# A change to a kernel

A Trainium2 kernel in raw Bass. Each change is traced through the code before it is run; then its result is given, and at the end why.

## The inputs

From the reference program:

~~~python
D_MODEL = 1024
BATCH = 1
SEQ = 512
DEPTH = 2
GRID_W = 64
CTX_LEN = 256
N_MIXERS = 2
N_ATT = (DEPTH + 1) // 2
N_RWKV = DEPTH // 2
HEAD_DIM = 64
ATT_Q_HEADS = D_MODEL // HEAD_DIM
ATT_KV_HEADS = ATT_Q_HEADS // 4
ATT_GROUP = ATT_Q_HEADS // ATT_KV_HEADS
WINDOW = 128
BLOCK = 128
ROPE_BASE = 10000.0
RWKV_HEADS = D_MODEL // HEAD_DIM
DECAY_LORA = 64
ICLR_LORA = 64
GATE_LORA = 128
D_FF = 4 * D_MODEL
NORM_EPS = 1e-6
GN_EPS = 64e-5
NEG_INF = -1e30
F32 = jnp.float32
PLE_DIM = 256
N_EVEN = (DEPTH + 1) // 2
N_ODD = DEPTH // 2
DA_HEADS = 4
DA_HEAD_DIM = 64
DA_V_DIM = 2 * DA_HEAD_DIM
DA_QK_WIDTH = DA_HEADS * 2 * DA_HEAD_DIM
DA_WIDTH = DA_HEADS * DA_V_DIM
HG_HEADS = 4
HG_KDIM = 128
HG_VDIM = 128
HG_KWIDTH = HG_HEADS * HG_KDIM
HG_WIDTH = HG_HEADS * HG_VDIM
HG_CHUNK = 64
DL_HEADS = 16
DL_HEAD_DIM = D_MODEL // DL_HEADS
DL_PAIRS = ((128, 1), (512, 4), (2048, 16))
FFN_DIM = 4 * D_MODEL
ROPE_THETA = 500000.0
ROT_DIM = 64 // 4
ALPHA = (2 * DEPTH) ** 0.25
def setup_inputs(seed=0):
    out = dict(first_inputs(seed))
    for name, value in second_inputs(seed + 1).items():
        if name != "x":
            out[name + "_2"] = value
    return out
def setup_inputs(seed=0):
    import zlib
    import numpy as np
    out = dict(_drawn_inputs(seed))
    spreads = {}
    factors = {'ada_b': 2.792,
     'att_q_gain': 8.0,
     'att_k_gain': 8.0,
     'att_sink': 8.0,
     'rwkv_w1': 5.484,
     'rwkv_w2': 5.829,
     'rwkv_gn_g': 3.213,
     'rwkv_gn_b': 46.947,
     'da_lambda_2': 5.601,
     'da_subln_g_2': 64.0,
     'hg_lb_logits_2': 26.859,
     'hg_norm_g_2': 64.0,
     'ple_norm_g_2': 4.297,
     'ln1_g_2': 4.101,
     'ln1_b_2': 4.279,
     'ln2_g_2': 4.182,
     'ln2_b_2': 4.528}
    for name, (base, spread) in spreads.items():
        noise = np.random.default_rng([zlib.crc32(name.encode()), seed]).standard_normal(out[name].shape)
        drawn = base * np.exp(spread * noise) if base else spread * noise
        out[name] = jnp.asarray(drawn.astype(out[name].dtype))
    for name, factor in factors.items():
        out[name] = (out[name] * factor).astype(out[name].dtype)
    return out
~~~

## The kernel

This version passes the check below. Parts that the changes do not touch are left out, as marked.

~~~python
from contextlib import ExitStack
import numpy as np
import concourse.bass as bass
from concourse import mybir
P = 128
F32 = mybir.dt.float32
F32R = mybir.dt.float32r
ALU = mybir.AluOpType
ACT = mybir.ActivationFunctionType
AX = mybir.AxisListType
MUL, ADD, SUB, MAX, MIN = ALU.mult, ALU.add, ALU.subtract, ALU.max, ALU.min
T = 512
TC = 256
TT = T + TC
# ... lines 15 to 23 left out
    at = 0
# ... lines 25 to 35 left out
class Sig:
# ... lines 37 to 39 left out
    def up(self, *key, by=1):
        self.n += by
        assert not self.final or self.value[key] == self.n, (self.name, key)
        self.value[key] = self.n
        return self.sem, by
    def at(self, *key):
        assert not self.final or key in self.value, (self.name, key)
        return self.sem, self.value.get(key, 1)
# ... lines 48 to 51 left out
    def also(self, *key):
        self.value[key] = self.n
# ... lines 54 to 98 left out
    for p, (_, stage, kc) in enumerate(PANELS):
# ... lines 100 to 110 left out
UNITS, PUNITS, FIRST = _units()
def program(nc, ins, out_d, scratch):
    ctx = ExitStack()
    uid = [0]
    def alloc(stack, shape, dt=F32, name="t"):
        uid[0] += 1
        return stack.enter_context(nc.sbuf_tensor(f"{name}{uid[0]}", shape, dt))
    sigs = []
    def sig(name):
        sigs.append(Sig(ctx, nc, name))
        return sigs[-1]
    def after(e, *done):
        for s in done:
            e.wait_ge(*s.all())
    B = [ctx.enter_context(nc.psum_tensor(f"ps{i}", [P, 512], F32)) for i in range(8)]
# ... lines 126 to 129 left out
    SPLIT0 = (alloc(ctx, [P, 8, P], F32R, "whi"), alloc(ctx, [P, 8, P], F32R, "wlo"))
# ... lines 131 to 137 left out
    SPLIT = {}
    def split_buffers(stage, st, n=2):
        SPLIT[stage] = [SPLIT0] + [(alloc(st, [P, 8, P], F32R, "whi"), alloc(st, [P, 8, P], F32R, "wlo"))
                                   for _ in range(n)]
# ... lines 142 to 167 left out
    def act_hi(e, u):
        p, kc, m, _, held, _ = UNITS[u]
        w = RW[p % RING][:, :].rearrange("p (k n) -> p k n", k=kc)[:, :, m * P:m * P + P]
        if m == 0:
            e.wait_ge(*w_in[p % RING].at(p))
        if held is not None:
            e.wait_ge(*unit_done[PANELS[UNITS[held][0]][1]].at("unit", held))
        e.activation(unit(u)[0][:, 0:kc, :], w, ACT.Copy).then_inc(*w_hi.up(u))
    def dve_lo(e, u):
        p, kc, m, _, _, _ = UNITS[u]
        w = RW[p % RING][:, :].rearrange("p (k n) -> p k n", k=kc)[:, :, m * P:m * P + P]
        hi, lo = unit(u)
        e.wait_ge(*w_hi.at(u))
        e.tensor_tensor(lo[:, 0:kc, :], w, hi[:, 0:kc, :].bitcast(F32), SUB).then_inc(*w_lo.up(u))
    def pe_tile(e, u, out, x):
        kc = UNITS[u][1]
        hi, lo = unit(u)
        e.wait_ge(*w_lo.at(u))
        for k in range(kc):
            xh, xl = x(k)
            e.matmul(out, hi[:, k, :], xh, start=k == 0, stop=False)
            e.matmul(out, lo[:, k, :], xh, start=False, stop=False)
            last = e.matmul(out, hi[:, k, :], xl, start=False, stop=k == kc - 1)
        return last
    c_in, v_in, x_in, r_in, cs_in = sig("cst_in"), sig("vec_in"), sig("x_in"), sig("ctx_in"), sig("tables0_in")
    sc_ac, sc_dv = sig("silu_exp"), sig("silu_dve")
    stS = ExitStack()
    SG = alloc(stS, [P, 2, T], name="sg")
    stC = ExitStack()
    CR = alloc(stC, [P, 8, TC], name="ctx")
# ... lines 198 to 208 stand in the diff
        e.dma_start(VEC[:, :], ins["vec"]).then_inc(*v_in.up("vec", by=16))
        e.dma_start(X[:, :, :], ins["xT"].rearrange("p (k t) -> p k t", k=8)).then_inc(*x_in.up("x", by=16))
        e.dma_start(CR[:, :, :], ins["ctxT"].rearrange("p (k t) -> p k t", k=8)).then_inc(*r_in.up("ctx", by=16))
        e.dma_start(CS[:, :, :], ins["cs0"].rearrange("p (a t) -> p a t", a=2)).then_inc(*cs_in.up("cs", by=16))
# ... lines 213 to 230 left out
    ad_mm, ad_tr, ad_ac, ad_dv = sig("ada_row_mm"), sig("ada_tr"), sig("ada_row"), sig("ada_add")
# ... lines 232 to 253 left out
    def ada_row(e, n):
# ... lines 255 to 257 left out
        e.activation(AROW[n % 2][:, :], ada_bank(n)[0:2, 0:256], ACT.Copy).then_inc(*ad_ac.up(n))
# ... lines 259 to 270 left out
            e.wait_ge(*ad_dv.at("one", l, which))
            e.tensor_tensor(m, m, vec(f"n{which + 1}{l}", 0, 8).unsqueeze(2).broadcast_to([P, 8, 2]),
                            MUL).then_inc(*ad_dv.up("mod", l, which))
    class Norm:
# ... lines 275 to 281 stand in the diff
            self.moved = [x for x in order if x[0] > 0]
        def sums(self, s):
            o, n, _ = self.segs[s]
            return self.A[:, o:o + n]
        def tile_act(self, e, i, ready):
# ... lines 287 to 290 left out
            else:
                j = self.moved.index((k, s))
                q = self.Q[j % 4][:, 0:self.segs[s][1]]
                if j > 3:
                    e.wait_ge(*self.dv.at("sum", *self.moved[j - 4]))
            e.activation(q, self.src(k, self.segs[s]), ACT.Square).then_inc(*self.ac.up("sq", k, s))
        def tile_dve(self, e, i, ready):
# ... lines 298 to 301 left out
            e.wait_ge(*self.ac.at("sq", k, s))
            if k > 1:
                e.wait_ge(*self.dv.at("sum", k - 1, s))
            e.tensor_tensor(self.sums(s), self.sums(s), self.Q[j % 4][:, 0:self.segs[s][1]],
                            ADD).then_inc(*self.dv.up("sum", k, s))
        def total(self, e, s):
            e.wait_ge(*self.dv.at("sum", 7, s))
# ... lines 309 to 317 left out
        def act_step(self, e, i):
# ... lines 319 to 324 left out
            if i > 0:
# ... lines 326 to 328 left out
                e.activation(self.hi[:, k, o:o + n], self.Q[(i - 1) % 4][:, 0:n],
                             ACT.Copy).then_inc(*self.ac.up("hi", s, k))
        def dve_step(self, e, i):
            if i < len(self.steps):
                s, k = self.steps[i]
                if k == 0:
                    e.wait_ge(*self.ac.at("r", s))
                if i < 4:
                    e.wait_ge(*self.dv.at("sum", *self.moved[-1]))
                else:
                    e.wait_ge(*self.dv.at("lo", *self.steps[i - 4]))
                n = self.segs[s][1]
                e.tensor_tensor(self.Q[i % 4][:, 0:n], self.src(k, self.segs[s]), self.sums(s),
                                MUL).then_inc(*self.dv.up("mul", s, k))
            if i > 1:
                s, k = self.steps[i - 2]
                o, n, _ = self.segs[s]
                e.wait_ge(*self.ac.at("hi", s, k))
                e.tensor_tensor(self.lo[:, k, o:o + n], self.Q[(i - 2) % 4][:, 0:n], self.hi[:, k, o:o + n].bitcast(F32),
                                SUB).then_inc(*self.dv.up("lo", s, k))
        def parts(self, e, s, x):
            def part(k):
                e.wait_ge(*self.dv.at("lo", s, k))
# ... lines 352 to 366 stand in the diff
    QTILES = [(0, 0), (1, 0), (0, 1), (1, 1)] + [(m, s) for m in range(2, 10) for s in range(2)]
    QNEXT = {0: 2, 3: 3, **{2 * m: m + 2 for m in range(2, 10)}}
    VTILES = [(m, s) for m in range(2) for s in range(2)]
    def qk_dst(t):
        m, s = QTILES[t]
        o, n, _ = BOTH[s]
        return QT[:, m, o:o + n] if m < 8 else KT[:, m - 8, o:o + n]
    def qk_gain(t):
        return vec("qg") if QTILES[t][0] < 8 else vec("kg")
    def hsrc(hi, lo, sg):
        return lambda k: (hi[:, k, sg[0]:sg[0] + sg[1]], lo[:, k, sg[0]:sg[0] + sg[1]])
    def ada0_pe(e):
# ... lines 379 to 382 left out
        n0.total(e, 0)
        n0.total(e, 1)
        ada_tr(e, 7)
    def ada0_act(e):
        for n in range(8):
            if n == 7:
                act_hi(e, QU)
# ... lines 390 to 421 left out
    def qkv_pe(e):
        def norm(t):
            n = BOTH[QTILES[t][1]][1]
            e.wait_ge(*qk_ac.at("sq", t))
            if t > 1:
                e.wait_ge(*qk_ac.at("ln", t - 2))
            e.matmul(B[4 + t % 2][:, 0:n], BONES, SQ[t % 2][:, 0:n], start=True, stop=True).then_inc(*qk_mm.up("norm", t))
        def rope(t):
            if QTILES[t][1] == 1:
                return
            e.wait_ge(*qk_dv.at("gain", t))
            if t > 0:
                e.wait_ge(*qk_dv.at("sin", max(x for x in range(t) if QTILES[x][1] == 0)))
            e.matmul(B[6][:, :], PERM[0], QR[t % 2][:, :], start=True, stop=True).then_inc(*qk_mm.up("rope", t))
        for t, (m, s) in enumerate(QTILES):
# ... lines 437 to 439 left out
            pe_tile(e, QU + m, B[t % 4][:, 0:BOTH[s][1]], x if m else n0.parts(e, s, x)).then_inc(
# ... lines 441 to 456 left out
    def qkv_vtr(e, t):
        e.wait_ge(*qk_ac.at("vcopy", t))
        if t > 0:
            e.wait_ge(*qk_dv.at("v", t - 1))
        else:
            e.wait_ge(*qk_ac.at("ln", 19))
        for b in range(BOTH[VTILES[t][1]][1] // P):
            i = e.transpose(B[4][:, b * P:b * P + P], VTMP[t % 2][:, b * P:b * P + P], ID)
# ... lines 465 to 467 left out
    def qkv_act(e):
        def norm(t):
            n = BOTH[QTILES[t][1]][1]
            r = RR[t % 2][:, 0:n]
            e.wait_ge(*qk_mm.at("norm", t))
            if t > 1:
                e.wait_ge(*qk_dv.at("gain", t - 2))
# ... lines 475 to 477 left out
        for t, (m, s) in enumerate(QTILES):
            n = BOTH[s][1]
            q, sq = QR[t % 2][:, 0:n], SQ[t % 2][:, 0:n]
            if t in QNEXT:
                act_hi(e, QU + QNEXT[t])
# ... lines 483 to 488 stand in the diff
                    e.wait_ge(*qk_mm.at("rope", t - 2))
            e.activation(q, B[t % 4][:, 0:n], ACT.Copy).then_inc(*qk_ac.up("copy", t))
            e.wait_ge(*qk_ac.at("copy", t))
            e.activation(sq, q, ACT.Square).then_inc(*qk_ac.up("sq", t))
        norm(19)
        for t, (m, s) in enumerate(VTILES):
            n = BOTH[s][1]
            e.wait_ge(*qk_mm.at(*(("unit", QU + 10 + m) if s else ("vtile", t))))
# ... lines 497 to 502 stand in the diff
            n = BOTH[s][1]
            q, d = QR[t % 2][:, 0:n], qk_dst(t)
            e.wait_ge(*qk_ac.at("r", t))
            i = e.scalar_tensor_tensor(out=d if s else q, in0=q, scalar=qk_gain(t), in1=RR[t % 2][:, 0:n], op0=MUL, op1=MUL)
            i.then_inc(*qk_dv.up("gain", t))
            if s:
                qk_dv.also("out", t)
        def rope(t):
            if QTILES[t][1] == 1:
                return
            q, sq, d = QR[t % 2][:, :], SQ[t % 2][:, :], qk_dst(t)
            e.wait_ge(*qk_dv.at("gain", t))
            e.tensor_tensor(d, q, CS[:, 0, :], MUL).then_inc(*qk_dv.up("cos", t))
            e.wait_ge(*qk_mm.at("rope", t))
            e.tensor_tensor(sq, B[6][:, :], CS[:, 1, :], MUL).then_inc(*qk_dv.up("sin", t))
            e.wait_ge(*qk_dv.at("sin", t))
            e.tensor_tensor(d, d, sq, ADD).then_inc(*qk_dv.up("out", t))
        e.wait_ge(*cs_in.all())
        for t, (m, s) in enumerate(QTILES):
            if t in QNEXT:
                dve_lo(e, QU + QNEXT[t])
# ... lines 524 to 526 left out
                rope(t - 2)
        gain(19)
        rope(18)
        for t, (m, s) in enumerate(VTILES):
            o, n, _ = BOTH[s]
# ... lines 532 to 549 stand in the diff
    ABASE = [sum(len(x) for x in ATILES[:n]) for n in range(NAU)]
    AWIN = {ABASE[n] + j: ATILES[n][j][2] < 4 for n in range(NAU) for j in range(len(ATILES[n]))}
    TBASE = [sum(len(AUNITS[x][2]) for x in range(n)) for n in range(NAU)]
    def att_score_read(e, t):
        if t >= 0:
            e.wait_ge(*(at_dv if AWIN[t] else at_ac).at("score", t))
# ... lines 556 to 567 stand in the diff
            e.wait_ge(*at_dv.at("prob", n, 3))
            nb = len(blocks)
            for j in range(nb + 2):
                if j < nb:
                    t = TBASE[n] + j
                    if t > 1:
                        e.wait_ge(*at_ac.at("pt", t - 2))
                    for i in range(4):
                        x = e.transpose(B[4 + t % 2][:, i * P:i * P + P], S4[n % 3][:, i, j * P:j * P + P], ID)
                    x.then_inc(*at_mm.up("tr", t))
# ... lines 578 to 587 stand in the diff
        for n in range(NAU + 2):
            if 0 < n < 17:
                ada_tr(e, 7 + n)
            if n < NAU:
                scores(n)
# ... lines 593 to 596 left out
    def att_act(e):
        def scores(n):
            for j, (i, i0, b0, cnt) in enumerate(ATILES[n]):
# ... lines 600 to 602 left out
                e.wait_ge(*at_mm.at("score", t))
                if n > 2:
                    e.wait_ge(*at_mm.at("s4", n - 3))
                e.activation(S4[n % 3][:, i, i0 * P:(i0 + cnt) * P], B[t % 4][:, 0:cnt * P], ACT.Copy,
                             scale=0.125).then_inc(*at_ac.up("score", t))
        def soft(n):
            nb, s, sm = len(AUNITS[n][2]), S4[n % 3], NSM[:, n % 3, :, :]
            e.wait_ge(*at_dv.at("neg", n))
            for i in range(4):
                e.activation(s[:, i, 0:nb * P], s[:, i, 0:nb * P], ACT.Exp, bias=sm[:, i, 1:2],
                             accum_out=sm[:, i, 2:3]).then_inc(*at_ac.up("exp", n, i))
            e.wait_ge(*at_dv.at("es", n))
            e.activation(sm[:, :, 3], sm[:, :, 3], ACT.Exp).then_inc(*at_ac.up("es", n))
        def out(n):
# ... lines 617 to 635 stand in the diff
            nb, s, sm = len(blocks), S4[n % 3], NSM[:, n % 3, :, :]
            for j, (i, i0, b0, cnt) in enumerate(ATILES[n]):
                t = ABASE[n] + j
                if not AWIN[t]:
                    continue
                e.wait_ge(*at_mm.at("score", t))
                if n > 2:
                    e.wait_ge(*at_mm.at("s4", n - 3))
                e.scalar_tensor_tensor(out=s[:, i, i0 * P:(i0 + cnt) * P], in0=B[t % 4][:, 0:cnt * P], scalar=0.125,
                                       in1=WM[:, mask:mask + cnt, :].rearrange("p a b -> p (a b)"), op0=MUL,
                                       op1=ADD).then_inc(*at_dv.up("score", t))
                at_dv.also("scores", n)
            if nw:
                e.wait_ge(*at_dv.at("scores", n))
            e.wait_ge(*at_ac.at("score", ABASE[n] + len(ATILES[n]) - 1))
            e.tensor_reduce(sm[:, :, 0], s[:, :, 0:nb * P], AX.X, MAX).then_inc(*at_dv.up("max", n))
            sk = VCOLS["sink"][0] + 4 * g
            e.wait_ge(*at_dv.at("max", n))
            e.tensor_tensor(sm[:, :, 1], sm[:, :, 0], VEC[:, sk:sk + 4], MAX).then_inc(*at_dv.up("smax", n))
            e.wait_ge(*at_dv.at("smax", n))
            e.tensor_scalar(sm[:, :, 1], sm[:, :, 1], -1.0, None, MUL).then_inc(*at_dv.up("neg", n))
        def soft(n):
            g, nb, s, sm = AUNITS[n][0], len(AUNITS[n][2]), S4[n % 3], NSM[:, n % 3, :, :]
            sk = VCOLS["sink"][0] + 4 * g
            e.wait_ge(*at_dv.at("neg", n))
            e.tensor_tensor(sm[:, :, 3], sm[:, :, 1], VEC[:, sk:sk + 4], ADD).then_inc(*at_dv.up("es", n))
            e.wait_ge(*at_ac.at("es", n))
            e.tensor_tensor(sm[:, :, 2], sm[:, :, 2], sm[:, :, 3], ADD).then_inc(*at_dv.up("den", n))
            e.wait_ge(*at_dv.at("den", n))
            e.reciprocal(sm[:, :, 2], sm[:, :, 2]).then_inc(*at_dv.up("rden", n))
            e.wait_ge(*at_dv.at("rden", n))
            for i in range(4):
                e.tensor_scalar(s[:, i, 0:nb * P], s[:, i, 0:nb * P], sm[:, i, 2:3], None,
# ... lines 669 to 690 stand in the diff
    class Proj:
        def __init__(self, u0, mm, ac, dv, src, segs, add, tail, then, ready=None):
            self.ready = ready
            self.u0, self.mm, self.ac, self.dv, self.src, self.segs, self.add = u0, mm, ac, dv, src, segs, add
# ... lines 695 to 713 left out
        def act(self, e):
            ns = len(self.segs)
            for m in range(9):
                if m < 6:
                    act_hi(e, self.u0 + m + 2)
                if m == 7:
                    for u in self.then:
                        act_hi(e, u)
# ... lines 722 to 724 left out
        def dve(self, e):
            ns = len(self.segs)
            for m in range(8):
                if m < 6:
                    dve_lo(e, self.u0 + m + 2)
                if m == 7:
                    for u in self.then:
                        dve_lo(e, u)
# ... lines 733 to 739 left out
    def gated(layer, part):
        def add(e, m, sg, b):
            d = res(m, sg)
            return e.scalar_tensor_tensor(out=d, in0=b, scalar=ADA[:, layer, part, m, sg[2]:sg[2] + 1], in1=d,
# ... lines 744 to 766 stand in the diff
            self.norm, self.tail, self.then, self.bank_read = norm, tail, then, bank_read
            self.stage, self.src, self.segs, self.gate, self.alpha, self.tick = stage, src, segs, gate, alpha, tick
            self.mm, self.ac, self.dv = sig(stage + "_mm"), sig(stage + "_act"), sig(stage + "_dve")
            unit_done[stage] = self.mm
            n_all = sum(s[1] for s in segs)
            self.HH, self.HL = HH, HL
            self.HD = [(alloc(st, [P, 4, n_all], F32R, "dh"), alloc(st, [P, 4, n_all], F32R, "dl")) for _ in range(2)]
            self.R = [alloc(st, [P, T], name="relu") for _ in range(2)]
            self.u0 = FIRST[stage]
# ... lines 776 to 783 left out
            for x in order:
                self.tiles.append(x + (f,))
# ... lines 786 to 799 left out
        def pe(self, e):
            for t, (kind, q, m, s, u, f) in enumerate(self.tiles):
# ... lines 802 to 809 left out
                else:
                    x = hsrc(*self.HD[q % 2], self.segs[s])
                    if m == 0 and s == 0:
                        e.wait_ge(*self.dv.at("slice", q))
# ... lines 814 to 818 left out
        def act(self, e):
            for t, (kind, q, m, s, u, f) in enumerate(self.tiles):
# ... lines 821 to 827 left out
                    self.tail.tile_act(e, t - 1 - self.end, self.dv.at("add", t - 1))
                if kind == "f":
                    r = self.R[f % 2][:, 0:n]
                    e.wait_ge(*self.mm.at(*self.key(t)))
                    if f > 1:
                        e.wait_ge(*self.dv.at("lo", f - 2))
                    e.activation(r, B[t % 6][:, 0:n], ACT.Relu).then_inc(*self.ac.up("relu", f))
                    e.wait_ge(*self.dv.at("sq", f))
                    if q > 1 and m == 0:
                        e.wait_ge(*self.mm.at("slice", q - 2))
                    e.activation(self.HD[q % 2][0][:, m, o:o + n], r, ACT.Copy).then_inc(*self.ac.up("hi", f))
# ... lines 839 to 841 left out
                self.tail.tile_act(e, t - self.end, self.dv.at("add", t))
        def dve(self, e):
            for t, (kind, q, m, s, u, f) in enumerate(self.tiles):
# ... lines 845 to 852 left out
                    self.tail.tile_dve(e, t - 1 - self.end, self.dv.at("add", t - 1))
                if kind == "f":
# ... lines 855 to 857 left out
                    e.tensor_tensor(r, r, r, MUL).then_inc(*self.dv.up("sq", f))
                    e.wait_ge(*self.ac.at("hi", f))
                    e.tensor_tensor(dl[:, m, o:o + n], r, dh[:, m, o:o + n].bitcast(F32),
                                    SUB).then_inc(*self.dv.up("lo", f))
# ... lines 862 to 875 left out
                self.tail.tile_dve(e, t - self.end, self.dv.at("add", t))
# ... lines 877 to 891 left out
    n1.hi, n1.lo = HH0, HL0
# ... lines 893 to 953 left out
        o, n, _ = sg
        return FE[o // CH:(o + n) // CH, :, idx, m, :].rearrange("c p t -> p c t")
    def ft_key(g, i, s):
        segs, u = MIXES[g][1], FU + MIXES[g][3] + i
# ... lines 958 to 966 left out
    def feat_pe(e):
        after(e, mlp0.dv)
        for s, sg in enumerate(BOTH):
            o, n, c = sg
            for k in range(8):
                e.wait_ge(*fn_ac.at("sq", s, k))
                e.matmul(B[s][:, 0:n], ONES, H[:, k, o:o + n], start=k == 0, stop=k == 7).then_inc(*fn_mm.up(s, k))
        def tile(g, i, s):
# ... lines 975 to 980 left out
            hi, lo = unit(u)
# ... lines 982 to 1046 left out
    def feat_act(e):
        after(e, mlp0.mm, mlp0.dv, ad_dv)
        for s, sg in enumerate(BOTH):
            o, n, c = sg
            for k in range(8):
                e.activation(H[:, k, o:o + n], res(k, sg), ACT.Square).then_inc(*fn_ac.up("sq", s, k))
# ... lines 1053 to 1067 left out
        def mix(g):
            mu, segs, nu, u0 = MIXES[g]
            a, z = segs[0][0], segs[-1][0] + segs[-1][1]
            for k in range(8):
# ... lines 1072 to 1074 left out
                e.activation(XMH[:, k, a:z], MX[k % 2][:, a:z], ACT.Copy).then_inc(*ft_ac.up("mix", g, k))
# ... lines 1076 to 1085 left out
        for s, (o, n, c) in enumerate(BOTH):
            e.wait_ge(*ft_mm.at(*ft_key(1, 0, s)))
            e.activation(LR[1][:, o:o + n], B[ft_bank(1, 0, s)][0:64, 0:n], ACT.Copy).then_inc(*ft_ac.up("evac", 1, 0, s))
        nexthi(1, 0)
        mix(2)
        for i in range(2):
            e.wait_ge(*ft_mm.at(*ft_key(2, i, 0)))
            e.activation(SG[:, i, :], B[ft_bank(2, i, 0)][:, :], ACT.Sigmoid).then_inc(*ft_ac.up("evac", 2, i, 0))
# ... lines 1094 to 1097 left out
        e.activation(A2[:, :], RW[p % RING][0:64, 1024:2048], ACT.Copy).then_inc(*ft_ac.up("a2"))
        for h in range(2):
            e.activation(TM[10 + h], RW[p % RING][:, h * T:h * T + T], ACT.Copy).then_inc(*ft_ac.up("w2", h))
        mix(3)
        e.wait_ge(*ft_dv.at("nb"))
        for i in range(8):
            e.wait_ge(*ft_mm.at(*ft_key(3, i, 0)))
            e.activation(BS[:, i, :], B[ft_bank(3, i, 0)][:, :], ACT.Copy).then_inc(*ft_ac.up("evac", 3, i, 0))
# ... lines 1106 to 1443 left out
    def blocks(t):
        return t.rearrange("d a p n -> (d a p) n")[:, 0:16 * CH].rearrange("p (i t) -> p i t", t=CH)[:, :, 0:16]
    def heads(t, d, par):
# ... lines 1447 to 1449 left out
        for seg, d, i, _ in SEGS:
# ... lines 1451 to 1938 left out
                    e.tensor_tensor(a0[:, :], a0[:, :], a[:, :], ADD).then_inc(*rd_dv.up("sum", n))
                    e.wait_ge(*rd_ac.at("hi", m))
                    e.tensor_tensor(RL[:, m, :], a0[:, :], RH[:, m, :].bitcast(F32), SUB).then_inc(*rd_dv.up("lo", m))
# ... lines 1942 to 2047 left out
    class Ffn:
        def __init__(self, l, dv):
            self.l, self.before, self.tail, self.then = l, dv, None, ()
            st = ExitStack()
# ... lines 2052 to 2054 left out
            Q = [alloc(st, [P, T], name="lq") for _ in range(3)]
            A, M, R = [alloc(st, [P, T], name="l" + x) for x in "amr"]
# ... lines 2057 to 2228 left out
    AAS = [[alloc(stE, [P, CH], name="aa") for _ in range(2)] for _ in range(2)]
# ... lines 2230 to 2256 left out
    DUNITS = [(h, qb) for qb in range(4) for h in range(4)]
# ... lines 2258 to 2272 left out
    def even_pe(e):
# ... lines 2274 to 2292 left out
        def scores(n):
            h, qb = DUNITS[n]
# ... lines 2295 to 2302 left out
        def out(n):
            h, qb = DUNITS[n]
# ... lines 2305 to 2337 left out
        def head(h, s):
            x_ = h % 2
            QP, KP, QO, KS = HW[x_]
            def intra(c):
                A, b = AAS[x_][c // 2 % 2], hbank(h, "a", c)
# ... lines 2343 to 2383 left out
    def even_act(e):
# ... lines 2385 to 2403 left out
        def soft(n):
            S, sm, nk = S2[n % 3], NS2[:, n % 3, :, :], DUNITS[n][1] * P + P
            e.wait_ge(*da_dv.at("neg", n))
            for c in range(2):
                e.activation(S[:, c, 0:nk], S[:, c, 0:nk], ACT.Exp, bias=sm[:, 1, c:c + 1],
                             accum_out=sm[:, 2, c:c + 1]).then_inc(*da_ac.up("exp", n, c))
        def out(n):
            qb = DUNITS[n][1]
# ... lines 2412 to 2497 left out
    def even_dve(e):
# ... lines 2499 to 2527 left out
        def scores(n):
            h, qb = DUNITS[n]
# ... lines 2530 to 2543 left out
        def soft(n):
            S, sm, nk = S2[n % 3], NS2[:, n % 3, :, :], DUNITS[n][1] * P + P
            e.wait_ge(*da_ac.at("exp", n, 1))
            e.reciprocal(sm[:, 2, 0:2], sm[:, 2, 0:2]).then_inc(*da_dv.up("rden", n))
            e.wait_ge(*da_dv.at("rden", n))
            e.tensor_tensor(sm[:, 2, 1:2], sm[:, 2, 1:2], SM[:, 4:5], MUL).then_inc(*da_dv.up("lden", n))
            e.wait_ge(*da_dv.at("lden", n))
            e.tensor_scalar(S[:, 0, 0:nk], S[:, 0, 0:nk], sm[:, 2, 0:1], None, MUL).then_inc(*da_dv.up("p0", n))
            e.wait_ge(*da_dv.at("p0", n))
            e.scalar_tensor_tensor(out=S[:, 0, 0:nk], in0=S[:, 1, 0:nk], scalar=sm[:, 2, 1:2], in1=S[:, 0, 0:nk],
                                   op0=MUL, op1=ADD).then_inc(*da_dv.up("prob", n))
        def out(n):
            h, qb = DUNITS[n]
# ... lines 2557 to 2576 left out
        e.tensor_tensor(L3[:, 1, :], lb2[:, 0, :], L3[:, 0, :], SUB).then_inc(*ev_dv.up("lba"))
        e.tensor_tensor(L3[:, 2, :], lb2[:, 1, :], L3[:, 0, :], SUB).then_inc(*ev_dv.up("lb1"))
# ... lines 2579 to 2587 left out
        for t in range(12, 28):
            dve_lo(e, EU + t + 2)
            m, bk = t % 4, B[t % 4]
            if t < 16 or t >= 24:
                e.wait_ge(*ev_ac.at("sig", t))
# ... lines 2593 to 2608 left out
        def head(h, s):
# ... lines 2610 to 2613 left out
            def intra(c):
                A, bk = AAS[x][c // 2 % 2], hbank(h, "a", c)
# ... lines 2616 to 2621 left out
                e.copy_predicated(A[r0:r0 + hf, 0:CH], MU[r0:r0 + hf, 0:CH], bk[r0:r0 + hf, 0:CH]).then_inc(
# ... lines 2623 to 2625 left out
            if s == 0:
# ... lines 2627 to 2631 left out
                e.tensor_tensor(c3(QP[:, :]), bc, bc[:, :, CH // 2 - 1:CH // 2].broadcast_to([P, 8, CH]),
                                SUB).then_inc(*hg_dv.up("qp", h))
                e.tensor_tensor(c3(KS[:, :]), bc[:, :, CH - 1:CH].broadcast_to([P, 8, CH]), bc,
                                SUB).then_inc(*hg_dv.up("ks", h))
# ... lines 2636 to 2667 left out
        for k in range(8):
            e.wait_ge(*ev_ac.at("hi", k))
            e.tensor_tensor(EXL[:, k, :], EOM[:, k, :], EXH[:, k, :].bitcast(F32), SUB).then_inc(*ev_dv.up("lo", k))
# ... lines 2671 to 2693 left out
    LUNITS = [(g, qb) for g in range(4) for qb in range(4)]
# ... lines 2695 to 2714 left out
    def odd_pe(e):
# ... lines 2716 to 2731 left out
        def scores(n, half):
            g, qb = LUNITS[n]
# ... lines 2734 to 2737 left out
            for i in (2 * half, 2 * half + 1):
                rows = slice(64 * (i % 2), 64 * (i % 2) + 64)
                if 4 * n + i > 1:
                    e.wait_ge(*dl_dv.at("score", (4 * n + i - 2) // 4, (i - 2) % 4))
                e.matmul(B[i % 2][:, 0:nk], Q8[g % 2][rows, i // 2, qb * P:qb * P + P], K8[g % 2][rows, i // 2, 0:nk],
                         start=True, stop=True).then_inc(*dl_mm.up("score", n, i))
        def out(n):
            g, qb = LUNITS[n]
# ... lines 2746 to 2750 left out
            for b in range(qb + 1):
                t = LBASE[n] + b
                if t > 1:
                    e.wait_ge(*dl_ac.at("pt", t - 2))
# ... lines 2755 to 2760 left out
            e.wait_ge(*dl_ac.at("pt", LBASE[n] + qb))
# ... lines 2762 to 2780 left out
    def odd_act(e):
        e.preload_act_table_set(LN_EXP)
        after(e, ffn0.mm, ffn0.dv)
        e.dma_start(OCS[:, :, :], ins["cs1"].rearrange("p (a t) -> p a t", a=2)).then_inc(*od_in.up("cs", by=16))
        e.dma_start(OMK[:, :, :], ins["mk"].rearrange("p (a t) -> p a t", a=4)).then_inc(*od_in.up("mk", by=16))
        act_hi(e, OU + 1)
        def tile(t):
# ... lines 2788 to 2793 left out
            e.activation(dst[:, :], B[5 + t % 2][:, :], ACT.Copy).then_inc(*od_ac.up("tile", t))
            act_hi(e, OU + t + 2)
        def soft(n):
            S, sm, nk = D4[n % 3], DNS[:, n % 3, :, :], LUNITS[n][1] * P + P
            e.wait_ge(*dl_dv.at("neg", n))
            for c in range(4):
                e.activation(S[:, c, 0:nk], S[:, c, 0:nk], ACT.Exp, bias=sm[:, 1, c:c + 1],
                             accum_out=sm[:, 2, c:c + 1]).then_inc(*dl_ac.up("exp", n, c))
        def out(n):
            g, qb = LUNITS[n]
            for b in range(qb + 1):
# ... lines 2805 to 2808 left out
                e.activation(DP[n % 2][:, b, :], B[2 + t % 2][:, :], ACT.Copy).then_inc(*dl_ac.up("pt", t))
            e.wait_ge(*dl_mm.at("o", n))
            e.activation(OOM[:, 2 * g:2 * g + 2, qb * P:qb * P + P], B[4][:, 0:256].rearrange(
                "p (a b) -> p a b", b=P), ACT.Copy).then_inc(*dl_ac.up("o", n))
        def high(k):
            e.activation(OXH[:, k, :], OOM[:, k, :], ACT.Copy).then_inc(*od_ac.up("hi", k))
# ... lines 2815 to 2831 left out
        e.wait_ge(*od_dv.at("lo", 7))
        ffn1.load(e)
        pj_odo.act(e)
    def odd_dve(e):
        dve_lo(e, OU + 1)
        e.wait_ge(*od_in.all())
        def turn(t):
# ... lines 2839 to 2847 left out
            if g > 1:
                e.wait_ge(*dl_mm.at("score", 4 * g - 5, 3))
# ... lines 2850 to 2853 left out
        def scores(n):
            qb = LUNITS[n][1]
# ... lines 2856 to 2859 left out
            for i in range(4):
                e.wait_ge(*dl_mm.at("score", n, i))
                e.scalar_tensor_tensor(out=S[:, i, 0:nk], in0=B[i % 2][:, 0:nk], scalar=0.125,
                                       in1=OMK[:, 3 - qb:4, :].rearrange("p a b -> p (a b)"), op0=MUL,
                                       op1=ADD).then_inc(*dl_dv.up("score", n, i))
            e.wait_ge(*dl_dv.at("score", n, 3))
# ... lines 2866 to 2868 left out
        def soft(n):
            S, sm, nk = D4[n % 3], DNS[:, n % 3, :, :], LUNITS[n][1] * P + P
            e.wait_ge(*dl_ac.at("exp", n, 3))
            e.reciprocal(sm[:, 2, :], sm[:, 2, :]).then_inc(*dl_dv.up("rden", n))
            e.wait_ge(*dl_dv.at("rden", n))
            for i in range(4):
                e.tensor_scalar(S[:, i, 0:nk], S[:, i, 0:nk], sm[:, 2, i:i + 1], None, MUL).then_inc(
                    *dl_dv.up("prob", n, i))
        def low(k):
            e.wait_ge(*od_ac.at("hi", k))
            e.tensor_tensor(OXL[:, k, :], OOM[:, k, :], OXH[:, k, :].bitcast(F32), SUB).then_inc(*od_dv.up("lo", k))
# ... lines 2880 to 2926 left out
    def vector_program(e):
# ... lines 2928 to 2930 left out
        att_dve(e)
# ... lines 2932 to 2935 left out
        read_dve(e)
        mlp1_dve(e)
        even_dve(e)
        ffn0.dve(e)
# ... lines 2940 to 2945 stand in the diff
    def sync_program(e):
        sp_panels(e, PIDX["loraB"])
        feat_sp(e)
        scan_sp(e)
# ... lines 2950 to 2954 left out
        after(e, o_out)
# ... lines 2956 to 3145 left out
        "at": nc.dram_tensor("s_at", (8, P, TT), dt, kind="Internal").ap(),
# ... lines 3147 to 3159 left out
~~~

## The check

Each version is built for the chip and then run in the instruction-level simulator with its race detector on. The run must end, and the outputs must be finite and agree with the reference within bounds. A version can fail by a data race, a semaphore race, a deadlock, NaN or inf, wrong values, a read of memory that it has not written, or a refusal by the build. The simulator fills memory that was never written with NaN and refuses most reads of bytes that still belong to an earlier tile.

## Change 1, to the kernel above

~~~diff
--- before.py
+++ after.py
@@ -198,11 +198,15 @@
     def res(k, sg):
         return X[:, k, :] if sg[2] == 0 else CR[:, k, :]
     stA = ExitStack()
-    KT = alloc(stA, [P, 2, TT], name="kt")
     VT = alloc(stA, [P, 6, 256], name="v")
     QT = alloc(stA, [P, 8, TT], name="qt")
-    CS = alloc(stA, [P, 2, T], name="cs")
     WM = alloc(stA, [P, 3, P], name="wm")
+    KW = alloc(stA, [P, 44, P], F32R, "kw")
+    KX = [KW[:, 12 * i:12 * i + 12, :].rearrange("p (a b) c -> p a (b c)", a=2) for i in range(2)]
+    KL = KW[:, 24:36, :].rearrange("p (a b) c -> p a (b c)", a=2)
+    QS = [KW[:, 36 + 4 * i:40 + 4 * i, :] for i in range(2)]
+    st2 = ExitStack()
+    CS = alloc(st2, [P, 2, T], name="cs")
     def start_act(e):
         e.preload_act_table_set(LN_EXP)
         e.dma_start(CST[:, :, :], ins["cst"].rearrange("p (a b) -> p a b", a=5)).then_inc(*c_in.up("cst", by=16))
@@ -275,7 +279,7 @@
         def __init__(self, name, st, src, hi, lo, segs, layer, which, banks, order):
             self.mm, self.ac, self.dv = sig(name + "_sum"), sig(name + "_act"), sig(name + "_dve")
             self.Q = [alloc(st, [P, T], name="nq") for _ in range(4)]
-            self.A = alloc(st, [P, sum(g[1] for g in segs)], name="na")
+            self.A = alloc(st, [P, T * len(segs)], name="na")
             self.src, self.hi, self.lo, self.segs = src, hi, lo, segs
             self.layer, self.which, self.banks, self.order = layer, which, banks, order
             self.steps = [(s, k) for s in range(len(segs)) for k in range(8)]
@@ -352,15 +356,21 @@
                 return x(k)
             return part
     TILEWISE = [(k, s) for k in range(8) for s in range(2)]
-    st2 = ExitStack()
+    KT = alloc(st2, [P, 2, TT], name="kt")
     split_buffers("qkv", st2)
     HH, HL = alloc(st2, [P, 8, TT], F32R, "hh"), alloc(st2, [P, 8, TT], F32R, "hl")
     n0 = Norm("norm0", st2, res, HH, HL, BOTH, 0, 0, (6, 4), [(k, s) for s in range(2) for k in range(8)])
-    SQ = [alloc(st2, [P, T], name="sq") for _ in range(2)]
-    QR = [alloc(st2, [P, T], name="qr") for _ in range(2)]
-    RR = [alloc(st2, [P, T], name="rr") for _ in range(2)]
-    VTMP = [alloc(st2, [P, T], name="vtmp") for _ in range(2)]
+    SQ, QR = n0.Q[0:2], n0.Q[2:4]
+    RR = [n0.A[:, 0:T], n0.A[:, T:2 * T]]
+    VTMP = [SG[:, 0, :], SG[:, 1, :]]
     st2.close()
+    HALF = [slice(0, 64), slice(64, P)]
+    at_mm, at_ac, at_dv, at_po = sig("att_mm"), sig("att_act"), sig("att_dve"), sig("att_pool")
+    AUNITS = []
+    for qb in range(6):
+        blk = [b for b in (qb - 1, qb, qb + 1) if 0 <= b < 4] if qb < 4 else []
+        for g in range(4):
+            AUNITS.append((g, qb * P, blk + [4, 5], len(blk), 1 if qb == 0 else 0))
     qk_mm, qk_ac, qk_dv = sig("qkv_mm"), sig("qkv_act"), sig("qkv_dve")
     unit_done["qkv"] = qk_mm
     QU = FIRST["qkv"]
@@ -483,6 +493,8 @@
             if t > 0:
                 norm(t - 1)
             e.wait_ge(*qk_mm.at(*tile_key(t, m, s, QU)))
+            if t == 0:
+                e.wait_ge(*n0.dv.at("lo", *n0.steps[-1]))
             if t > 1:
                 e.wait_ge(*qk_dv.at("out", t - 2))
                 if QTILES[t - 2][1] == 0:
@@ -497,6 +509,25 @@
             if t > 1:
                 e.wait_ge(*qk_mm.at("vtr", t - 2))
             e.activation(VTMP[t % 2][:, 0:n], B[t % 4][:, 0:n], ACT.Copy).then_inc(*qk_ac.up("vcopy", t))
+            if t == 0:
+                e.wait_ge(*qk_dv.at("out", 19))
+            if t < 2:
+                for g in (2 * t, 2 * t + 1):
+                    rows, other = HALF[g % 2], HALF[1 - g % 2]
+                    e.activation(KX[g % 2][rows, t, :], KT[rows, t, :], ACT.Copy).then_inc(*at_ac.up("kh", g))
+                    e.wait_ge(*at_ac.at("kh", g))
+                    e.activation(KX[g % 2][other, t, :], KX[g % 2][rows, t, :].bitcast(F32),
+                                 ACT.Copy).then_inc(*at_ac.up("kx", g))
+            if t == 2:
+                for n in range(2):
+                    queries(e, n)
+    def queries(e, n):
+        g, q0 = AUNITS[n][0], AUNITS[n][1]
+        rows = HALF[g % 2]
+        if n > 1:
+            e.wait_ge(*at_mm.at("scores", n - 2))
+        e.activation(QS[n % 2][rows, :, :], QT[rows, 4 * (g // 2):4 * (g // 2) + 4, q0:q0 + P],
+                     ACT.Copy).then_inc(*at_ac.up("qh", n))
     def qkv_dve(e):
         def gain(t):
             m, s = QTILES[t]
@@ -532,18 +563,18 @@
             e.wait_ge(*qk_mm.at("vtr", t))
             e.tensor_copy(VT[:, o // P:(o + n) // P, m * P:m * P + P],
                           B[4][:, 0:n].rearrange("p (a b) -> p a b", b=P)).then_inc(*qk_dv.up("v", t))
-    O = alloc(stA, [P, 8, TT], name="o")
+            if t < 2:
+                for g in (2 * t, 2 * t + 1):
+                    rows = HALF[g % 2]
+                    e.wait_ge(*at_ac.at("kh", g))
+                    e.tensor_tensor(KL[rows, t, :], KT[rows, t, :], KX[g % 2][rows, t, :].bitcast(F32),
+                                    SUB).then_inc(*at_dv.up("kl", g))
+    OH, OL = alloc(stA, [P, 8, TT], F32R, "oh"), alloc(stA, [P, 8, TT], F32R, "ol")
     st2 = ExitStack()
     S4 = [alloc(st2, [P, 4, 640], name="s4") for _ in range(3)]
-    PT = [alloc(st2, [P, 5, 512], name="pt") for _ in range(2)]
+    PT = [alloc(st2, [P, 512], name="pt") for _ in range(3)] + [SG[:, 0, :], SG[:, 1, :]]
     NSM = alloc(st2, [P, 3, 4, 8], name="nsm")
     st2.close()
-    at_mm, at_ac, at_dv = sig("att_mm"), sig("att_act"), sig("att_dve")
-    AUNITS = []
-    for qb in range(6):
-        blk = [b for b in (qb - 1, qb, qb + 1) if 0 <= b < 4] if qb < 4 else []
-        for g in range(4):
-            AUNITS.append((g, qb * P, blk + [4, 5], len(blk), 1 if qb == 0 else 0))
     NAU = len(AUNITS)
     ATILES = [[(i,) + r for i in range(4) for r in (([(0, blocks[0], nw)] if nw else []) + [(nw, 4, 2)])]
               for _, _, blocks, nw, _ in AUNITS]
@@ -556,12 +587,19 @@
     def att_pe(e):
         def scores(n):
             g, q0, blocks, nw, mask = AUNITS[n]
-            rows = slice(64 * (g % 2), 64 * (g % 2) + 64)
+            rows = HALF[g % 2]
+            if n < 4:
+                e.wait_ge(*at_ac.at("kx", g))
+                e.wait_ge(*at_dv.at("kl", g))
+            e.wait_ge(*at_po.at("ql", n))
             for j, (i, i0, b0, cnt) in enumerate(ATILES[n]):
                 t = ABASE[n] + j
+                keys = slice(b0 * P, (b0 + cnt) * P)
                 att_score_read(e, t - 4)
-                e.matmul(B[t % 4][:, 0:cnt * P], QT[rows, 4 * (g // 2) + i, q0:q0 + P],
-                         KT[rows, g // 2, b0 * P:(b0 + cnt) * P], start=True, stop=True).then_inc(*at_mm.up("score", t))
+                e.matmul(B[t % 4][:, 0:cnt * P], QS[n % 2][:, i, :], KX[g % 2][:, g // 2, keys], start=True, stop=False)
+                e.matmul(B[t % 4][:, 0:cnt * P], QS[n % 2][rows, i, :], KL[rows, g // 2, keys], start=False,
+                         stop=True).then_inc(*at_mm.up("score", t))
+            at_mm.also("scores", n)
         def out(n):
             g, q0, blocks, nw, mask = AUNITS[n]
             rows = slice(64 * (g % 2), 64 * (g % 2) + 64)
@@ -578,10 +616,10 @@
                     if j == nb - 1:
                         at_mm.also("s4", n)
                 if j == 2 and n > 0:
-                    e.wait_ge(*at_dv.at("o", n - 1))
+                    e.wait_ge(*at_dv.at("ol", n - 1))
                 if j > 1:
                     e.wait_ge(*at_ac.at("pt", TBASE[n] + j - 2))
-                    x = e.matmul(B[6][rows, :], VT[:, blocks[j - 2], 64 * g:64 * g + 64], PT[n % 2][:, j - 2, :],
+                    x = e.matmul(B[6][rows, :], VT[:, blocks[j - 2], 64 * g:64 * g + 64], PT[j - 2][:, :],
                                  start=j == 2, stop=j == nb + 1)
             x.then_inc(*at_mm.up("o", n))
         after(e, qk_dv, qk_ac)
@@ -617,19 +655,39 @@
             for j in range(len(AUNITS[n][2])):
                 t = TBASE[n] + j
                 e.wait_ge(*at_mm.at("tr", t))
-                if n > 1:
-                    e.wait_ge(*at_mm.at("o", n - 2))
-                e.activation(PT[n % 2][:, j, :], B[4 + t % 2][:, :], ACT.Copy).then_inc(*at_ac.up("pt", t))
+                if n > 0:
+                    e.wait_ge(*at_mm.at("o", n - 1))
+                e.activation(PT[j][:, :], B[4 + t % 2][:, :], ACT.Copy).then_inc(*at_ac.up("pt", t))
+        def high(n):
+            g, q0 = AUNITS[n][0], AUNITS[n][1]
+            rows = HALF[g % 2]
+            e.wait_ge(*at_mm.at("o", n))
+            e.activation(OH[rows, 4 * (g // 2):4 * (g // 2) + 4, q0:q0 + P],
+                         B[6][rows, :].rearrange("p (a b) -> p a b", a=4), ACT.Copy).then_inc(*at_ac.up("oh", n))
         after(e, qk_mm, qk_dv)
         for n in range(NAU + 2):
             if n < NAU:
                 scores(n)
             if n > 1:
                 out(n - 2)
+            if 0 < n < NAU - 1:
+                queries(e, n + 1)
             if 0 < n <= NAU:
                 soft(n - 1)
+            if n >= NAU:
+                act_hi(e, FIRST["wo"] + n - NAU)
             if n < 16:
                 ada_row(e, 8 + n)
+            if n > 1:
+                high(n - 2)
+    def att_pool(e):
+        e.wait_ge(*qk_dv.at("out", 19))
+        for n in range(NAU):
+            g, q0 = AUNITS[n][0], AUNITS[n][1]
+            rows, other = HALF[g % 2], HALF[1 - g % 2]
+            e.wait_ge(*at_ac.at("qh", n))
+            e.tensor_tensor(QS[n % 2][other, :, :], QT[rows, 4 * (g // 2):4 * (g // 2) + 4, q0:q0 + P],
+                            QS[n % 2][rows, :, :].bitcast(F32), SUB).then_inc(*at_po.up("ql", n))
     def att_dve(e):
         def scores(n):
             g, q0, blocks, nw, mask = AUNITS[n]
@@ -669,22 +727,24 @@
                                 MUL).then_inc(*at_dv.up("prob", n, i))
         def out(n):
             g, q0, blocks, nw, mask = AUNITS[n]
-            rows = slice(64 * (g % 2), 64 * (g % 2) + 64)
-            e.wait_ge(*at_mm.at("o", n))
-            e.tensor_copy(O[rows, 4 * (g // 2):4 * (g // 2) + 4, q0:q0 + P],
-                          B[6][rows, :].rearrange("p (a b) -> p a b", a=4)).then_inc(*at_dv.up("o", n))
+            rows = HALF[g % 2]
+            heads = slice(4 * (g // 2), 4 * (g // 2) + 4)
+            e.wait_ge(*at_ac.at("oh", n))
+            e.tensor_tensor(OL[rows, heads, q0:q0 + P], B[6][rows, :].rearrange("p (a b) -> p a b", a=4),
+                            OH[rows, heads, q0:q0 + P].bitcast(F32), SUB).then_inc(*at_dv.up("ol", n))
         after(e, qk_mm, qk_dv)
         for n in range(NAU + 2):
             if 0 < n < 17:
                 ada_add(e, 7 + n)
             if n < NAU:
                 scores(n)
+            if 0 < n <= NAU:
+                soft(n - 1)
+            if n >= NAU:
+                dve_lo(e, FIRST["wo"] + n - NAU)
             if n > 1:
                 out(n - 2)
-            if 0 < n <= NAU:
-                soft(n - 1)
-    split_buffers("wo", stA)
-    OH, OL = alloc(stA, [P, 8, TT], F32R, "oh"), alloc(stA, [P, 8, TT], F32R, "ol")
+    SPLIT["wo"] = [SPLIT0, (KW[:, 0:8, :], KW[:, 8:16, :]), (KW[:, 16:24, :], KW[:, 24:32, :])]
     stA.close()
     wo_mm, wo_ac, wo_dv = sig("wo_mm"), sig("wo_act"), sig("wo_dve")
     unit_done["wo"] = wo_mm
@@ -744,23 +804,12 @@
                                           op0=MUL, op1=ADD)
         return add
     def wo_act(e):
-        after(e, at_mm, at_dv)
-        for u in range(2):
-            act_hi(e, FIRST["wo"] + u)
-        for k in range(8):
-            e.activation(OH[:, k, :], O[:, k, :], ACT.Copy).then_inc(*wo_ac.up("hi", k))
         pj_wo.act(e)
     def wo_dve(e):
-        after(e, at_mm, at_dv)
         e.wait_ge(*ad_dv.at(23))
-        for u in range(2):
-            dve_lo(e, FIRST["wo"] + u)
-        for k in range(8):
-            e.wait_ge(*wo_ac.at("hi", k))
-            e.tensor_tensor(OL[:, k, :], O[:, k, :], OH[:, k, :].bitcast(F32), SUB).then_inc(*wo_dv.up("lo", k))
         pj_wo.dve(e)
     def wo_pe(e):
-        e.wait_ge(*wo_dv.at("lo", 7))
+        after(e, at_dv)
         pj_wo.pe(e)
     class Mlp:
         def __init__(self, stage, src, segs, st, HH, HL, gate, alpha, tick, norm, tail=None, then=(), bank_read=None):
@@ -2940,6 +2989,7 @@
         odd_dve(e)
         ffn1.dve(e)
     def pool_program(e):
+        att_pool(e)
         feat_pool(e)
         scan_pool(e)
         read_pool(e)
~~~

### Trace

1. Hunks, in order.
- KT leaves `stA`. CS moves to an early `st2`. `KW` [P,44,P] F32R appears with views KX (blocks 0-23), KL (24-35), QS (36-43).
- Norm's `A` becomes T*len(segs) wide.
- KT is allocated in `st2`. SQ/QR alias `n0.Q`, RR aliases `n0.A`, VTMP aliases SG. The `at_*` signals move up and `at_po` is new.
- `qkv_act` gains a wait at t == 0, the key copies `kh`/`kx`, and `queries`.
- `qkv_dve` gains `kl`. O goes, OH/OL come earlier, and PT becomes five blocks, two of them in SG.
- `att_pe` scores become two matmuls per tile, PV reads `PT[j - 2]`, and the B[6] wait is on `ol`.
- `att_act` gains `high`, `queries`, `act_hi`. `att_pool` is new. DVE `out` writes OL, and its order changes.
- The wo splits sit in KW, the wo preambles go, and `wo_pe` waits for all of `at_dv`. `pool_program` calls `att_pool`.

2. Shapes of KW. 12 blocks with a=2 give [P,2,768], matching KT[:, m-8, 0:768]. QS is [P,4,128]. For g = 0..3, g//2 equals the t in which `kh` writes it, and g%2 picks KX and rows. For n = 23, g = 3 and QS[1] is used with rows 64-127. Since n%2 = g%2, each QS buffer keeps the same hi half for all units. The views fit.

3. The product. Matmul 1 contracts 128 rows: hi queries on `rows`, low ones on `other`, against the hi keys in both halves. Matmul 2 adds hi queries times low keys, K=64. This drops only low times low. `start=True, stop=False` then `start=False` go to the same bank back to back, with no other group opening in it between. The accumulation holds.

4. Operands. ACT copies and the Pool subtract write 64 partitions starting at another half than their inputs; both Pool inputs start on the same partition and lie in SBUF. The Trainium skill does not say that an output must start where its inputs do. DVE `out` has one PSUM input and one SBUF input. No printed line makes these illegal.

5. Space. Qkv phase before: 42496 (KT, VT, QT, CS, WM) + 93184 = 135680 bytes. After: 54784 (VT, QT, WM, KW) + 88064 = 142848. Attention after: 54784 + 49152 + 30720 + 6144 + 384 = 141184. The ring and other buffers are left out, so the total cannot be formed. Allocations between CS and the rest of `st2` are also unseen.

6. Can SQ, QR or RR be overwritten while Norm still uses Q and A? At t == 0 ACT runs `e.wait_ge(*n0.dv.at("lo", *n0.steps[-1]))`, and the last `lo` follows every `mul` that reads A and every Q read on DVE. The `hi` it waits for came from ACT before `qkv_act`: the printed loop there holds no `act_step`. RR is first written by `norm(0)` at t = 1. Sums occupy columns 0..767 of 1024. Safe, with no circle visible.

7. The key copies: is KT complete when ACT reads it? The only added wait is at V tile 0: `e.wait_ge(*qk_dv.at("out", 19))`. QTILES has (9,0) at index 18 and (9,1) at index 19, so KT[:, 1, 0:512] belongs to tile 18 and KT[:, 1, 512:768] to tile 19. The tail of the DVE program reads `gain(19)` then `rope(18)`.

8. The signal values. In `gain(19)`, s is 1, so `qk_dv.up("gain", 19)` sets some value v and `qk_dv.also("out", 19)` records v. `rope(18)` follows: cos is v+1, sin is v+2, out is v+3. The wait is met at v. At that moment `e.tensor_tensor(d, q, CS[:, 0, :], MUL)` and `e.tensor_tensor(d, d, sq, ADD)` for d = KT[:, 1, 0:512] may still lie ahead. The index is larger but the increment is earlier.

9. Which copies does this reach? At t = 0, g = 0 and 1 read KT[rows, 0, :], tiles 16 and 17; `rope(16)` precedes `gain(19)`, so these are covered. At t = 1, g = 2 and 3 run `e.activation(KX[g % 2][rows, t, :], KT[rows, t, :], ACT.Copy)` with t = 1, all 768 columns, including tile 18's 512.

10. Does another wait close it before t = 1? ACT there waits `qk_mm.at("unit", QU + 10)`, since VTILES[1] is (0,1). That is V's projection; its weight split `dve_lo(QU + 10)` is issued at t = 16 (QNEXT[16] = 10), before `rope(18)`. The vtr wait applies only for `t > 1`, so not here. PE's chain to DVE's later work is `qk_dv.at("v", t - 1)` in `qkv_vtr(1)`, but vtr(1) needs `vcopy` 1, which needs V tile 1 first. So V tile 1 cannot inherit it. `norm(19)` waits for gain(17) only. Lines 441 to 456 of the PE program are left out; on the printed lines nothing orders DVE's tile-18 writes before ACT's `kh` of g = 2 and 3. ACT's in-order queue orders nothing on DVE.

11. What of the neighbours? `queries(0)` and `queries(1)`, and Pool, read QT tiles up to 15, whose `out` precedes `gain(19)`. DVE's `kl` of g = 2, 3 follows v(1), which waits vtr(1) and through it v(0), issued after `rope(18)`. Only the ACT read of slot 1 is exposed.

12. KT's bytes reused in attention. DVE's `v` 3 follows all `kl`, and ACT waits for all of `qk_dv`; DVE waited every `kh` before `kl`. OH's writes over KT come after those waits.

13. QS reuse. `queries(n)` waits `at_mm.at("scores", n - 2)`, and PE waited `ql(n - 2)` before those matmuls, so Pool's read is over too. Pool waits `qh(n)`. Closed.

14. PT, single now: PT[j] of unit n waits `o(n - 1)`. For nb = 5, PT[3] and PT[4] use SG, whose VTMP reads end before ACT's wait on `qk_mm`. In B[6], ACT's `high` follows `o(n)`, DVE waits `oh(n)`, and PE waits `ol(n - 1)` at j == 2.

15. Circles. In ACT's iteration n, `high(n - 2)` needs `o(n - 2)`, which needs `prob(n - 2)` from DVE iteration n-1 and `ol(n - 3)`, which needs `oh(n - 3)` from ACT iteration n-1. `queries(n + 1)` needs only scores n-1. Nothing points forward.

16. Splits of wo in KW blocks 0-31: `act_hi` at n = 24 follows `soft(23)`, whose `neg` 23 follows all of unit 23's scores, so KX and KL are no longer read. QS at 36-43 is untouched. `wo_pe` waits for all of `at_dv`, whose `ol` values follow `oh`.

17. Weighing. The one fault found is the wait on tile 19's value, which precedes tile 18's rotary result, while ACT copies all of KT slot 1. The missing order exists on every schedule, though the numbers may come out right when ACT is slow. A detector should report it before any value is compared. The remaining risks are unseen PE waits and the space total. Forecast: an unordered DVE write and ACT read of KT.

Verdict before the run: it fails with a data race (chance of passing: 17 in 100).

### Result

The version failed with a data race.

~~~text
RaceCondition: Single-core race (core 0)
READ(kt22) without proper synchronization with prior op WRITE(kt22) which is DVE instruction #121, but this READ is only synchronized with DVE instructions through #118.
Prior Instruction I-23083 : DVE TensorTensor wait:S[qkv_dve]>=49 out=[dt.float32@kt22_set+768:[[1536, 128], [1, 512]]] in=[dt.float32@kt22_set+768:[[1536, 128], [1, 512]], dt.float32@nq29_set:[[512, 128], [1, 512]]] op=AluOpType.add  update:S[qkv_dve]++1
Current Instruction I-30250 : ACT Activation out=[dt.float32r@kw20_set+768:[[5632, 64], [1, 768]]] in=[dt.float32@kt22_set+768:[[1536, 64], [1, 768]], 0, 1, 0] func=ActivationFunctionType.Copy  update:S[att_act]++1
~~~

## Trying a fix

Steps 7 to 10 found it: DVE #121 on `kt22` is tile 18's final add, which raises `qkv_dve` to 50; the "out" 19 wait stops at #118, `gain(19)`, value 47. ACT must wait for "out" 18. Pool's identical wait reads only QT, already complete.

~~~diff
--- before.py
+++ after.py
@@ -511,5 +511,5 @@
             e.activation(VTMP[t % 2][:, 0:n], B[t % 4][:, 0:n], ACT.Copy).then_inc(*qk_ac.up("vcopy", t))
             if t == 0:
-                e.wait_ge(*qk_dv.at("out", 19))
+                e.wait_ge(*qk_dv.at("out", 18))
             if t < 2:
                 for g in (2 * t, 2 * t + 1):
~~~

Value 50 is the last rotary increment, so every KT write precedes all four key copies, and `kl` inherits that order through `kh`. The wait follows `vcopy` 0, and `vtr` 1 already needs `v` 0, which DVE issues after `rope(18)`, so no new circle appears. No count or space changes. A pass is expected; the main risk is a later race hidden by this one, likely where wo's splits in KW meet left-out buffers. Chance of passing: 73 in 100.

The patched version passed the check.

The run confirms that waiting for "out" 18 orders the key copies, and the check met no second fault; it was not run on a chip. This cures the fault and keeps the change. The guard stands at t == 0, so the slot 0 copies, which need only tiles 16 and 17, also wait for tile 18. The argument that no circle arises rests partly on left-out PE lines; the run ended, so it met none.

## Why change 1 failed

A wait on a counting semaphore covers only the increments up to the value it names; the number of a tile does not fix that value. The Trainium skill's big-picture page gives the ground: engines are ordered only through semaphores, and unsynced access to the same memory is a real hazard. Before the change, PE's scores read KT behind `after(e, qk_dv, qk_ac)`. A chip could copy unfinished keys.

The trace in hindsight. The forecast before the run was right; steps 8 and 9 decided it. Step 7's "The only added wait is at V tile 0" is false: `e.wait_ge(*at_ac.at("kh", g))` is added too, at t = 0 and 1. Step 10's "`norm(19)` waits for gain(17) only" is false: it also prints `e.wait_ge(*qk_mm.at("norm", t))`. Neither changes the finding.

Step 10 rested on left-out PE lines, and the message settles that they do not order this pair. Steps 4 and 5 left operands and space open; the patched version built and passed the check with both unchanged.

To carry over. When a reader waits on one key of a counting semaphore, compute that key's value and compare it with the count of the last write to the bytes it reads, unless another wait orders the two: a higher tile index, or a key set by `also`, may carry an earlier count.
